# A change to a kernel

A Trainium2 kernel in Tile. Each change is traced through the code before it is run; then its result is given, and at the end why.

## The inputs

From the reference program:

~~~python
D_MODEL = 1024
BATCH = 1
SEQ = 512
DEPTH = 1
D_INNER = 2 * D_MODEL
D_ATTN = D_INNER // 2
D_SSM = D_INNER - D_ATTN
SB_HEAD_DIM = 64
SB_HEADS = D_ATTN // SB_HEAD_DIM
SSM_HEAD_DIM = 64
SSM_HEADS = D_SSM // SSM_HEAD_DIM
SSM_GROUPS = 2
SSM_STATE = 128
CONV_WIDTH = 4
SSD_CHUNK = 128
Q_BLOCK = 128
NORM_EPS = 1e-6
D_XBC = D_SSM + 2 * SSM_GROUPS * SSM_STATE
D_PROJ = 4 * D_ATTN + D_XBC + SSM_HEADS + D_SSM
DT_MIN = 1e-3
DT_MAX = 1e-1
DEPTH_2 = 2
N_MIXERS = 2
RWKV_HEAD = 64
RWKV_HEADS = D_MODEL // RWKV_HEAD
DECAY_LORA = 64
AAA_LORA = 64
MV_LORA = 32
GATE_LORA = 160
GN_EPS = 64e-5
N_RWKV_BRANCHES = 6
ATT_HEADS = 16
QK_HEAD = 64
V_HEAD = 64
Q_LORA = 256
KV_LORA = 128
IDX_HEADS = 8
IDX_DIM = 64
TOPK_MAX = 256
DSA_IN = Q_LORA + KV_LORA + IDX_DIM + IDX_HEADS
REL_BUCKETS = 32
REL_MAX_DIST = 128
D_FF = 2816
CONV_W = 3
DN_ALPHA = (2 * DEPTH_2) ** 0.25
DN_BETA = (8 * DEPTH_2) ** -0.25
LN_EPS = 1e-5
_drawn_inputs = setup_inputs
def setup_inputs(seed=0):
    out = dict(first_inputs(seed))
    for name, value in second_inputs(seed + 1).items():
        if name != "x":
            out[name + "_2"] = value
    return out
def setup_inputs(seed=0):
    import zlib
    import numpy as np
    out = dict(_drawn_inputs(seed))
    spreads = {}
    factors = {'conv_b': 6.389,
     'd_skip': 3.56,
     'rwkv_w1_2': 4.648,
     'rwkv_w2_2': 4.692,
     'rwkv_a0_2': 5.624,
     'rwkv_k_k_2': 8.0,
     'rwkv_k_a_2': 4.902,
     'rwkv_lnx_g_2': 8.0,
     'rwkv_lnx_b_2': 8.0,
     'dsa_q_norm_g_2': 8.0,
     'dsa_kv_norm_g_2': 8.0,
     'dsa_kidx_g_2': 8.0,
     'dsa_kidx_b_2': 8.0,
     'ffn_conv_b_2': 6.081}
    for name, (base, spread) in spreads.items():
        noise = np.random.default_rng([zlib.crc32(name.encode()), seed]).standard_normal(out[name].shape)
        drawn = base * np.exp(spread * noise) if base else spread * noise
        out[name] = jnp.asarray(drawn.astype(out[name].dtype))
    for name, factor in factors.items():
        out[name] = (out[name] * factor).astype(out[name].dtype)
    return out
~~~

## The kernel

This version passes the check below. Parts that the changes do not touch are left out, as marked.

~~~python
import itertools
import math
import re
from contextlib import ExitStack
import numpy as np
import concourse.bass as bass
import concourse.tile as tile
from concourse import mybir
F32 = mybir.dt.float32
F32R = mybir.dt.float32r
BF16 = mybir.dt.bfloat16
I32 = mybir.dt.int32
AF = mybir.ActivationFunctionType
OP = mybir.AluOpType
PSUM = bass.MemoryType.PSUM
# ... lines 16 to 18 left out
T = 512
D = 1024
NB = 4
NEG = -1.0e30
def _constants():
# ... lines 24 to 26 left out
    parts = {
        "ident": (r == c),
        "tri": (r <= c),
        "strict": np.where(c >= r, NEG, 0.0),
        "causal": np.where(c > r, NEG, 0.0),
        "blk": h64,
        "cen": (r == c) - h64 / 64.0,
        "gram": np.where(c < 64, (r % 64) < (c % 64), (r % 64) <= (c % 64)),
        "rst64": np.broadcast_to((np.arange(256) % 64 != 0)[None, :], (128, 256)),
        "two": np.stack([i < 64, i >= 64], axis=1),
# ... lines 37 to 43 stand in the diff
    where, cols, at = {}, [], 0
    for n, a in parts.items():
        where[n] = (at, a.shape[1])
        at += a.shape[1]
        cols.append(np.asarray(a, np.float32))
    return np.ascontiguousarray(np.concatenate(cols, axis=1)), where
CONST, CWHERE = _constants()
def _cols(a):
    a = np.asarray(a)
    a = a.reshape(-1, a.shape[-1] // 128, 128)
    return a.reshape(-1, 128).T
def _cm(w):
    k, m = w.shape
    return np.ascontiguousarray(w.reshape(k // 128, 128, m // 128, 128).transpose(2, 1, 0, 3))
def _tm(w, n=512):
    k, m = w.shape
    return np.ascontiguousarray(w.reshape(k // 256, 2, 128, m // n, n).transpose(3, 0, 2, 1, 4))
def _tm4(w):
    return np.ascontiguousarray(w.reshape(2, 4, 128, -1, 256).transpose(3, 0, 2, 1, 4)).reshape(-1, 2, 128, 1024)
def _pad(a, rows):
    out = np.zeros((rows,) + a.shape[1:], a.dtype)
    out[:a.shape[0]] = a
    return out
# ... lines 67 to 90 left out
class Kern:
    def __init__(self, ctx, tc, io):
        self.ctx, self.tc, self.nc, self.io = ctx, tc, tc.nc, io
        nc = self.nc
        self.nw = 0
        self.wx, self.wt, self.turn_w = None, None, 0
        self.const = ctx.enter_context(tc.tile_pool(name="const", bufs=1))
        self.wp = ctx.enter_context(tc.tile_pool(name="wp", bufs=2))
        self.sm = ctx.enter_context(tc.tile_pool(name="sm", bufs=4))
        self.drp = ctx.enter_context(tc.tile_pool(name="drp", bufs=1, space=DRAM))
        self.pad(self.const, 416)
        self.pad(self.sm, 352)
# ... lines 103 to 105 left out
        self.ident = self.c("ident")
# ... lines 107 to 110 left out
    def constants(self, part):
        nc, n = self.nc, 40
        if part == 0:
            self.ones = self.const.tile([128, 128], F32, name="ones")
            nc.vector.memset(self.ones, 1.0)
            nc.sync.dma_start(self.ident, self.io["cst"][:, :128])
# ... lines 117 to 121 left out
        nc.vector.tensor_copy(self.identb, self.ident)
# ... lines 123 to 128 left out
    def c(self, n):
        a, w = CWHERE[n]
        return self.cst[:, a:a + w]
# ... lines 132 to 134 left out
    def psum(self, **banks):
        assert sum(banks.values()) <= 8
        self.banks, self.turn = banks, 0
# ... lines 138 to 141 left out
    def bank(self, tag):
        tag = tag if tag in self.banks else "w"
        return self.psp.tile([128, 512], F32, name="ps_" + tag, tag=tag, bufs=self.banks[tag])
# ... lines 145 to 147 left out
    def wload(self, src, n=1024):
        raw = self.wp.tile([128, 1024], F32, name="raw", bufs=3)
        self.nc.sync.dma_start(raw[:, :n], src)
        return raw
    def wsplit(self, raw, n=1024, tag=None, eng=None):
        if tag:
            hi = self.wt.tile([128, 512], F32R, name=tag + "h", bufs=1)
            lo = self.wt.tile([128, 512], F32R, name=tag + "l", bufs=1)
        else:
            self.turn_w ^= 1
            pool = self.wx if self.wx and self.turn_w else self.wp
            hi = pool.tile([128, 1024], F32R, name="whi", bufs=2)
            lo = pool.tile([128, 1024], F32R, name="wlo", bufs=2)
        self.nc.scalar.activation(hi[:, :n], raw[:, :n], AF.Copy)
        self.nw += eng is None
        eng = eng or (self.nc.vector if self.nw % 2 else self.nc.gpsimd)
        eng.tensor_sub(lo[:, :n], raw[:, :n], hi[:, :n])
        return hi, lo
    def weight(self, src, n=1024, tag=None, eng=None):
        return self.wsplit(self.wload(src, n), n, tag, eng)
    def split(self, f, hi, lo, eng=None):
        self.nc.vector.tensor_copy(hi, f)
        (eng or self.nc.gpsimd).tensor_sub(lo, f, hi)
    def mm3(self, out, wh, wl, xh, xl, first, last):
        mm = self.nc.tensor.matmul
        return (mm(out, wh, xh, start=first, stop=False), mm(out, wh, xl, start=False, stop=False),
                mm(out, wl, xh, start=False, stop=last))
# ... lines 175 to 178 left out
    def proj_tm(self, w, xs, kn, done, late, tail=None, halves=(0, 1)):
        pm = {(b, n): self.bank("w") for b in range(NB) for n in halves}
# ... lines 181 to 184 left out
        for kk in range(ks):
            for n in halves:
                wt = self.weight(w[n, kk])
# ... lines 188 to 190 left out
        wt = {n: [self.weight(w[n, ks + i]) for i in range(late)] for n in halves}
# ... lines 192 to 205 left out
    def to_cm2(self, pool, b, x, out, gain, bias, eng=None):
# ... lines 207 to 213 left out
        for h in range(2):
# ... lines 215 to 223 left out
            hi, lo = (o[:, h * 4:h * 4 + 4, bs] for o in out)
# ... lines 225 to 242 left out
    def bcast_row(self, src, name, bufs=2):
# ... lines 244 to 248 left out
def stage_in(K, hp, sp, yp):
    nc, tc, io = K.nc, K.tc, K.io
    K.mod = K.const.tile([128, 24], F32, name="mod")
    K.gs = K.const.tile([128, 8], F32, name="gs")
    K.cact = hp.tile([128, D], F32, name="cact")
    xbc = {}
    with tc.tile_pool(name="inp", bufs=1, side="left", reuse_waits="tile") as ip, tc.manual_schedule(engines=ENG | {ET.SP}):
        pm = start(K, hp, ip)
        K.constants(1)
    with tc.tile_pool(name="sc", bufs=1, side="left", reuse_waits="tile") as tp:
# ... lines 259 to 269 left out
        for c in range(4):
            cs = slice(c * 128, (c + 1) * 128)
# ... lines 272 to 274 left out
    K.y = [xbc[m] for m in range(8)]
    return [xbc[8], xbc[9]], [xbc[10], xbc[11]], da, ac_d
def start(K, hp, ip):
    nc, io = K.nc, K.io
# ... lines 279 to 292 left out
    cs = K.sm.tile([128, 8], F32, name="cs")
# ... lines 294 to 305 left out
    sq = ip.tile([128, D], F32, name="sq")
# ... lines 307 to 310 left out
        nc.scalar.activation(sq, xt[b], AF.Square, accum_out=ssq[:, b:b + 1])
# ... lines 312 to 344 left out
    K.h = []
    pm = {t: K.bank("pj") for t in FIRST}
    for m in range(8):
        f = ip.tile([128, T], F32, name="hf", bufs=2)
        nc.vector.scalar_tensor_tensor(f, xT[:, m], K.gs[:, m:m + 1], pb, op0=OP.mult, op1=OP.mult)
        nc.vector.tensor_add(K.mod[:, m:m + 1], K.mod[:, m:m + 1], K.p("b_ada", m))
        hi = hp.tile([128, T], F32R, name=f"hh{m}")
        lo = hp.tile([128, T], F32R, name=f"hl{m}")
        nc.scalar.activation(hi, f, AF.Identity, bias=K.mod[:, m:m + 1])
# ... lines 354 to 377 left out
    nc.vector.scalar_tensor_tensor(w, w, 1.0, K.cact, op0=OP.mult, op1=OP.mult, accum_out=K.mod[:, m:m + 1])
    nc.vector.tensor_add(K.mod[:, m:m + 1], K.mod[:, m:m + 1], K.p("b_ada", m))
def block_one(K, dump):
    nc, tc, io = K.nc, K.tc, K.io
# ... lines 382 to 394 left out
        K.xp_stack = K.ctx.enter_context(ExitStack())
        K.mp = K.xp_stack.enter_context(tc.tile_pool(name="mp", bufs=1, side="left", reuse_waits="tile"))
        K.xp = K.xp_stack.enter_context(tc.tile_pool(name="xp", bufs=1, side="left", reuse_waits="tile"))
        K.xT = K.xp.tile([128, 8, T], F32, name="xT")
        mark(nc, 'mix')
        with K.psum(w=8):
            K.late = mix_out(K, norm, dump)
class Stick:
    def __init__(self, K, op):
        self.K, self.nc, self.op = K, K.nc, op
        K.o = [op.tile([128, T], F32, name=f"o{m}") for m in range(8)]
        self.q, self.k, self.v, self.sg, self.po, self.be, self.at = {}, {}, {}, {}, {}, {}, {}
# ... lines 407 to 418 left out
    def weight(self):
        K = self.K
        if not self.ahead:
            n, m = next(self.next)
            self.ahead.append((n, m, K.weight(K.io["w_" + n][m])))
        w = self.ahead.pop()
        e = next(self.next, None)
        if e is not None:
            self.ahead.append(e + (K.weight(K.io["w_" + e[0]][e[1]]),))
        return w
    def dense(self):
        K, nc = self.K, self.nc
        up, dn = slice(0, 64), slice(64, 128)
        ap, vf = self.ap, None
        for _ in self.order:
# ... lines 434 to 448 left out
            if n in "qk":
# ... lines 450 to 458 left out
                else:
                    lo = self.kl[m % 2]
# ... lines 461 to 480 left out
    def square(self, n, x):
# ... lines 482 to 485 left out
        else:
            sq = self.ap.tile([128, T], F32, name="sq", bufs=2)
# ... lines 488 to 490 left out
        K, nc, ap = self.K, self.nc, self.ap
        mm = nc.tensor.matmul
# ... lines 493 to 514 left out
        K, nc, ap = self.K, self.nc, self.ap
# ... lines 516 to 521 left out
            at = ap.tile([128, T], F32, name="at", bufs=4)
# ... lines 523 to 528 left out
        K, nc, ap = self.K, self.nc, self.ap
# ... lines 530 to 541 left out
        K, nc = self.K, self.nc
# ... lines 543 to 571 left out
        K, nc = self.K, self.nc
# ... lines 573 to 579 left out
def attention(K, op, steps):
    W = Stick(K, op)
    with K.tc.tile_pool(name="att", bufs=1, side="left", reuse_waits="tile") as W.ap:
        with K.tc.manual_schedule(engines=ENG):
            W.walk(steps)
    return W.norm
def mix_out(K, norm, dump):
    nc, tc, io = K.nc, K.tc, K.io
    K.xres = K.drp.tile([T, D], F32, name="xres0")
    with ExitStack() as st:
# ... lines 590 to 623 left out
        def part(b, n, pm, r):
            s = slice(n * 512, (n + 1) * 512)
            t = mp.tile([128, 512], F32, name="mx", bufs=2)
            nc.vector.scalar_tensor_tensor(t, pm, r[:, b:b + 1], gb[:, s], op0=OP.mult, op1=OP.mult)
            return t, s
# ... lines 629 to 631 left out
        def two(b, n, pm):
# ... lines 633 to 679 left out
def conv_silu(K, sp, out, ps, m):
# ... lines 681 to 686 left out
    nc.scalar.activation(sg, out, AF.Sigmoid)
    nc.vector.tensor_mul(out, out, sg)
def ssd(K, sp, bT, cT, da, ac_d):
    nc = K.nc
    mm = nc.tensor.matmul
# ... lines 692 to 700 left out
    for i, (c, g) in enumerate(units):
        cs, hs = slice(c * 128, (c + 1) * 128), slice(g * 8, g * 8 + 8)
# ... lines 703 to 707 left out
        for m in range(4):
            nc.tensor.transpose(px[:, m * 128:(m + 1) * 128], xs[g * 4 + m][:, cs], K.ident)
        mm(pc[:, :128], bT[g][:, cs], cT[g][:, cs], start=True, stop=True)
        if c < 3:
            nc.tensor.transpose(pc[:, 128:256], bT[g][:, cs], K.ident)
# ... lines 713 to 717 left out
        if c < 3:
            bt = sp.tile([128, 128], F32, name="bt")
            nc.scalar.activation(bt, pc[:, 128:256], AF.Copy)
            de = K.sm.tile([128, 8], F32, name="de", bufs=1)
# ... lines 722 to 732 left out
        if c < 3:
            cd = K.sm.tile([128, 8], F32, name="cd", bufs=1)
            nc.vector.tensor_copy(cd, abc[:, :, 127])
        if c:
            nc.gpsimd.tensor_mul(abc, abc, cT[g][:, cs][:, None, :].to_broadcast([128, 8, 128]))
# ... lines 738 to 749 left out
        py = K.bank("sd")
# ... lines 751 to 757 left out
        for mi in range(4):
            m = g * 4 + mi
            nc.vector.scalar_tensor_tensor(xs[m][:, cs], xs[m][:, cs], K.p("d_skip", m),
# ... lines 761 to 763 left out
def ssd_dt(K, sp, pm):
# ... lines 765 to 769 left out
    a = K.sm.tile([16, 1], F32, name="dta")
# ... lines 771 to 778 left out
    for c in range(4):
        cs = slice(c * 128, (c + 1) * 128)
        nc.vector.tensor_tensor_scan(acT[:, cs], K.ones[:16], n[:, cs], 0.0, OP.mult, OP.add)
# ... lines 782 to 785 left out
RC, RL, HT = 8, 64, 256
NKV = 8
NTMP, NAR, NBK, NNT, NVG = 3, 6, 4, 2, 4
H2 = [slice(0, 64), slice(64, 128)]
def rwkv(K):
    nc, tc, io = K.nc, K.tc, K.io
    sr = ExitStack()
    right = lambda n, bufs=1: sr.enter_context(tc.tile_pool(name=n, bufs=bufs, side="right", reuse_waits="tile"))
    lp = right("lp")
    rT = [lp.tile([128, T], F32, name=f"r{m}") for m in range(8)]
    hw = lp.tile([128, T], F32R, name="hw")
# ... lines 797 to 803 stand in the diff
    half = lp.tile([128, 32], F32, name="half")
    K.pad(lp, 256)
    for i, n in enumerate(("k_a", "k_k", "w0", "a0")):
        nc.vector.tensor_scalar(half[:, i * 8:i * 8 + 8], K.p(n, 0, 8), 0.5, None, op0=OP.mult)
    nc.vector.tensor_scalar(omka, half[:, :8], -1.0, 1.0, op0=OP.mult, op1=OP.add)
    kvp = right("kv", NKV)
    xkp = right("xk", 9)
    x1s = ExitStack()
    x1 = x1s.enter_context(tc.tile_pool(name="x1", bufs=1, side="right", reuse_waits="tile")).tile(
        [128, 8, HT + 1], F32, name="x1")
    hid = (hw, ha, hgh, hgl, hgr)
    with K.psum(pj=4, acc=4), tc.tile_pool(name="xx", bufs=1, side="left", reuse_waits="tile") as xp, \
            tc.tile_pool(name="xm", bufs=XM, side="left", reuse_waits="tile") as xmp, \
# ... lines 817 to 820 left out
    with K.psum(kp=1, pj=1, ch=2, db=2, gm=2), \
            tc.tile_pool(name="wk", bufs=1, side="left", reuse_waits="tile") as wk:
        K.wt = wk
        W = Wkv(K, wk, kvp, xkp, x1s, right, rT, kr, xv, x1, omix, hw, ha, hgh, hgl, hgr, omka, half)
# ... lines 825 to 828 left out
class Front:
# ... lines 830 to 833 left out
        self.K, self.nc, self.xp, self.xmp, self.xkp, self.rT, self.kr, self.hid = K, K.nc, xp, xmp, xkp, rT, kr, hid
        self.x1 = x1
        self.xx = xp.tile([128, 8, T], F32, name="xx")
        self.x, self.f, self.w, self.pm = {}, {}, {}, {}
    def tile(self, i, h, m):
        K, nc = self.K, self.nc
        ts = slice(h * HT, (h + 1) * HT)
        if (i, h) == (0, 0):
            self.shift(m, 0)
        x, xx = K.xT[:, m, ts], self.xx[:, m, ts]
        if i < 6:
            f = self.xp.tile([128, HT], F32, name="xf", bufs=4)
            nc.vector.scalar_tensor_tensor(f, xx, K.p("mix", i * 8 + m), x, op0=OP.mult, op1=OP.add)
        else:
            f = x if i == 6 else xx
        pool = self.xkp if i == 2 else self.xmp
        hi = pool.tile([128, HT], F32R, name="xh")
        lo = pool.tile([128, HT], F32R, name="xl")
        if i > 5 and m % 2:
            nc.vector.tensor_copy(hi, f)
        else:
            nc.scalar.activation(hi, f, AF.Copy)
        self.f[i, h, m] = f
        self.x[i, h, m] = hi, lo
    def shift(self, m, h):
        nc, x, xx = self.nc, self.K.xT[:, m], self.xx[:, m]
        lo, hi = h * HT, (h + 1) * HT
        if h == 0:
            nc.vector.tensor_scalar(xx[:, 0:1], x[:, 0:1], -1.0, None, op0=OP.mult)
            lo = 1
        nc.vector.tensor_sub(xx[:, lo:hi], x[:, lo - 1:hi - 1], x[:, lo:hi])
# ... lines 865 to 868 left out
    def lower(self):
        for n, t in enumerate(self.TILES):
            hi, lo = self.x[t]
            (self.nc.vector if t[0] > 1 and n % 2 else self.nc.gpsimd).tensor_sub(lo, self.f.pop(t), hi)
# ... lines 873 to 895 left out
    def weights(self):
        K, nc, io = self.K, self.nc, self.K.io
        for n, k in enumerate([j for j in self.JOBS[:16]] + [(6, 0), (7, 0), (5, 0), (5, 1)]):
            if k[0] == 7:
                r3 = raw.rearrange("p (k c) -> p k c", k=8)
# ... lines 901 to 904 left out
            else:
                raw = K.wload({0: lambda: io["w_r"][k[2], k[1]], 1: lambda: io["w_k3"][k[2], k[1]],
                               6: lambda: io["w_wa"], 5: lambda: io["w_g1"][k[1]]}[k[0]]())
            hi = K.wp.tile([128, 1024], F32R, name="whi", bufs=2)
            lo = K.wp.tile([128, 1024], F32R, name="wlo", bufs=2)
            nc.scalar.activation(hi, raw, AF.Copy)
            yield
            (nc.vector if n % 3 else nc.gpsimd).tensor_sub(lo, raw, hi)
            self.w[k] = hi, lo
            yield
    def dense(self):
        K = self.K
        for i, kk, n in self.JOBS:
            wh, wl = self.w[(i, kk, n) if i < 2 else (i, kk)]
            if i < 2:
                if kk == 0:
                    self.pm[i, n] = [K.bank("acc" if n ^ i else "pj") for _ in range(4)]
                for k in range(2):
                    for m in range(4):
                        s = slice(k * 512 + m * 128, k * 512 + m * 128 + 128)
                        K.mm3(self.pm[i, n][m][:, :HT], wh[:, s], wl[:, s], *self.x[i, 0, 2 * kk + k], kk + k == 0,
# ... lines 926 to 928 left out
            else:
# ... lines 930 to 933 left out
                for k in range(8):
                    s = slice(k * 128, (k + 1) * 128)
                    K.mm3(o, wh[:, s], wl[:, s], *self.x[i, n, k], i != 7 and k == 0, i != 6 and k == 7)
# ... lines 937 to 953 left out
    def hidden(self, i, kk, pm):
        K, nc = self.K, self.nc
        hw, ha, hgh, hgl, hgr = self.hid
        f = self.xp.tile([128, T], F32, name="lf", bufs=1)
        def stacked(out, rs, ot):
            nc.vector.tensor_copy(out[rs], f[rs])
            nc.vector.scalar_tensor_tensor(out[ot], f[rs], 1.0, out[rs], op0=OP.mult, op1=OP.subtract)
        if i == 7:
            for n in range(2):
                hs = slice(n * HT, (n + 1) * HT)
                nc.scalar.activation(f[:64, hs], pm[n][:64, :HT], AF.Tanh)
                nc.scalar.activation(f[64:, hs], pm[n][64:, :HT], AF.Copy)
            stacked(hw, *H2)
            stacked(ha, H2[1], H2[0])
        elif kk == 0:
# ... lines 969 to 976 stand in the diff
    "wtdudut2du2d2ut4uwdt2ut2dt3uteu3dudu2tdu2wut2wdtutu2dudurtdwdtdtdtududu2drt2vtu3d3evdrd2e3r"
)
class Wkv:
    def __init__(self, K, wk, kvp, xkp, x1s, right, rT, kr, xv, *rest):
        self.K, self.wk, self.nc, self.kvp, self.xkp, self.x1s, self.right, self.rT = (K, wk, K.nc, kvp, xkp, x1s, right,
                                                                                      rT)
        (self.x1, self.omix, self.hw, self.ha, self.hgh, self.hgl, self.hgr, self.omka, self.half_) = rest
        self.d, self.S, self.ended = {u: {"kr": kr[u], "r": None} for u in range(4)}, {}, set()
        self.x = {-1: xv}
        io = K.io
# ... lines 987 to 997 left out
    def t(self, n, shape, bufs=2):
        return self.wk.tile(shape, F32, name=n, bufs=bufs)
    def parts(self, f, eng):
        hi = self.xkp.tile([128, HT], F32R, name="xh")
        lo = self.xkp.tile([128, HT], F32R, name="xl")
        self.nc.scalar.activation(hi, f, AF.Copy)
        eng.tensor_sub(lo, f, hi)
        return hi, lo
    def second(self):
        nc, K = self.nc, self.K
        for i in (1, 0, 2):
            self.x[i] = []
            for m in range(8):
# ... lines 1011 to 1017 left out
                self.x[i].append(self.parts(f, nc.gpsimd))
                yield
    def dense(self):
        K, nc = self.K, self.nc
        for n, u in self.jobs:
            x = self.x[-1 if u < 4 else "r kr v".split().index(n)]
            pm = K.bank("kp")
            for j in range(2):
                wh, wl = self.next_weight()
                out = pm[:, j * HT:(j + 1) * HT]
                for k in range(8):
                    s = slice(k * 128, (k + 1) * 128)
                    K.mm3(out, wh[:, s], wl[:, s], *x[k], k == 0, k == 7)
# ... lines 1031 to 1039 left out
    def next_weight(self, more=True):
        def load(n):
            self.nw += 1
            self.ahead.append(self.K.weight(n, eng=self.nc.vector if self.nw % 2 else self.nc.gpsimd))
        if more is not None:
# ... lines 1045 to 1047 left out
        if more is not False:
            n = next(self.srcs, None)
            if n is not None:
                load(n)
        return w if more is not None else None
    def out(self):
        K, nc, io = self.K, self.nc, self.K.io
# ... lines 1055 to 1070 left out
        def norm(b):
            mv = K.sm.tile([128, 2], F32, name="mv")
            nc.vector.bn_aggr(mv, st[b].rearrange("p a b -> p (a b)"))
            v = K.sm.tile([128, 1], F32, name="lnv")
# ... lines 1075 to 1080 left out
        for p in range(8):
            assert p // 2 in self.ended
            x.append(self.parts(self.rT[p][:, :HT], nc.gpsimd))
            yield
        for n in range(4):
            pm = K.bank("kp")
            w = []
            for b in range(2):
                out, bs = pm[:, b * HT:(b + 1) * HT], slice(b * 128, (b + 1) * 128)
                for k in range(8):
# ... lines 1091 to 1095 left out
                    K.mm3(out, x[k][0][:, bs], x[k][1][:, bs], w[k // 4][0][:, s], w[k // 4][1][:, s], k == 0, k == 7)
# ... lines 1097 to 1104 left out
        x, pm = {}, {}
        for n, kk in OUT:
            wh, wl = self.next_weight()
            for k in (2 * kk, 2 * kk + 1):
                if k not in x:
                    assert 4 + k // 2 in self.ended
                    x[k] = self.parts(self.rT[k][:, HT:], nc.vector)
                    yield
                for b in range(2):
# ... lines 1114 to 1116 left out
                    K.mm3(pm[b, n], x[k][0][:, bs], x[k][1][:, bs], wh[:, s], wl[:, s], k == 0, k == 7)
# ... lines 1118 to 1126 left out
        hf, q = divmod(u, 4)
        return (2 * q, 2 * q + 1), slice(hf * HT, (hf + 1) * HT)
    def lora(self, u):
        K, nc, io = self.K, self.nc, self.K.io
        mm = nc.tensor.matmul
        o = self.d[u]
        ps, ts = self.unit(u)
        lh, ll = K.weight(io["w_l2"][u % 4][:, :512], 512, "l2", nc.gpsimd)
        yield
        for i, n, h, b in ((0, "s", self.hw, 16), (1, "a", self.ha, 24)):
            pm = K.bank("pj")
            o[n] = self.t(n, [128, T], 1)
            for j, p in enumerate(ps):
                s = slice((j * 2 + i) * 128, (j * 2 + i + 1) * 128)
                js = slice(j * HT, (j + 1) * HT)
                mm(pm[:, js], lh[:, s], h[:, ts], start=True, stop=False)
                mm(pm[:, js], ll[:, s], h[:, ts], start=False, stop=True)
# ... lines 1144 to 1149 left out
            yield
    def prepare(self, u):
        K, nc = self.K, self.nc
        mm = nc.tensor.matmul
        ps, ts = self.unit(u)
        o = self.d[u]
        sq = []
        for hf, p in enumerate(ps):
            sq.append(self.t("tmp", [128, 256], NTMP))
# ... lines 1159 to 1178 stand in the diff
        c3 = lambda t: t.rearrange("p (c l) -> p c l", l=RL)
        for hf, p in enumerate(ps):
            js = slice(hf * HT, (hf + 1) * HT)
            kr, s = o["kr"][:, js], o["s"][:, js]
            r = self.rT[p][:, ts]
            Pi = s
            nc.vector.tensor_tensor_scan(Pi, K.c("rst64"), s, 0.0, OP.mult, OP.add)
            yield
            P = self.t("P", [128, 256])
# ... lines 1188 to 1190 left out
            e = o["pe", hf] = K.sm.tile([128, 4], F32, name="pend", bufs=8)
            ar = o["ar", hf] = self.t("ar", [128, 4, 2, RL], NAR)
            bk = o["bk", hf] = self.t("bk", [128, 4, 2, RL], NBK)
            nc.vector.scalar_tensor_tensor(ar[:, :, 0, 1:], c3(kr)[:, :, 1:], K.p("k_k", p), c3(P)[:, :, :RL - 1],
                                           op0=OP.mult, op1=OP.mult)
            nc.vector.tensor_scalar(ar[:, :, 0, 0], c3(kr)[:, :, 0], K.p("k_k", p), None, op0=OP.mult)
# ... lines 1197 to 1200 left out
            for h, rs in enumerate(H2):
# ... lines 1202 to 1208 left out
            for h, rs in enumerate(H2):
                nc.gpsimd.tensor_mul(bk[rs, :, 1 - h], c3(k2)[rs], c3(Pi)[rs])
            nc.gpsimd.tensor_mul(ar[:, :, 1, :], c3(r), c3(P))
# ... lines 1212 to 1215 left out
    def pairwise(self, u):
        K, nc = self.K, self.nc
        mm = nc.tensor.matmul
        o = self.d[u]
        rn = o["rn"]
# ... lines 1221 to 1223 left out
        for hf in range(2):
            ar, bk = o["ar", hf], o["bk", hf]
            hs = slice(hf * 4, hf * 4 + 4)
            G = o["G", hf] = self.t("G", [128, 2, 4, RL], NVG)
            pg = [K.bank("gm"), K.bank("gm")]
            for c in range(4):
                for h, rs in enumerate(H2):
                    mm(pg[h][:, c * 128:(c + 1) * 128], c2(bk[rs, c]), c2(ar[rs, c]), start=True, stop=True)
            yield
            g4 = [p.rearrange("p (c l) -> p c l", c=4) for p in pg]
            for h, rs in enumerate(H2):
                nc.vector.tensor_mul(o["NT"][rs, hs], g4[h][rs, :, :64], rn[rs, hs, None].to_broadcast([64, 4, RL]))
            yield
            for h, rs in enumerate(H2):
                ot = H2[1 - h]
                nc.vector.tensor_mul(G[:, h], g4[h][:, :, 64:], K.c("gram")[:, None, 64:].to_broadcast([128, 4, 64]))
# ... lines 1240 to 1243 left out
        for c in range(RC):
            for rs in H2:
                mm(pt[rs, c * 64:(c + 1) * 64], o["ar", c // 4][rs, c % 4, 0], K.ident[rs, rs], start=True, stop=True)
# ... lines 1247 to 1250 left out
        K, nc = self.K, self.nc
# ... lines 1252 to 1281 left out
    def inverse64(self, u):
        K, nc = self.K, self.nc
        mm = nc.tensor.matmul
# ... lines 1285 to 1303 left out
        nc.scalar.activation(Y, c3(pY, 16), AF.Copy, scale=K.c("odd16"))
# ... lines 1305 to 1312 left out
        XT = o["XT"] = self.xt[u % 2]
# ... lines 1314 to 1335 left out
    def fold(self, u):
        K, nc = self.K, self.nc
        mm = nc.tensor.matmul
# ... lines 1339 to 1341 left out
        XT, rn = o["XT"], o["rn"]
        pb = K.bank("db")
        for c in range(RC):
            for rs in H2:
                mm(pb[rs, c * 64:(c + 1) * 64], XT[rs, c], o["aT"][rs, c], start=True, stop=True)
        yield
        W = self.t("W", [128, RC, RL], 1)
        nc.vector.tensor_mul(W, c3(pb), rn[:, :, None].to_broadcast([128, RC, RL]))
        yield
        pb = K.bank("db")
        for c in range(RC):
            for rs in H2:
                mm(pb[rs, c * 64:(c + 1) * 64], XT[rs, c], o["Z"][rs, c], start=True, stop=True)
        yield
        for h, rs in enumerate(H2):
            nc.vector.tensor_mul(o["VU"][rs, h], c3(pb)[rs], rn[rs, :, None].to_broadcast([64, RC, RL]))
        yield
        pb = [K.bank("db"), K.bank("db")]
        for c in range(RC):
            hf, cc = divmod(c, 4)
            for h, rs in enumerate(H2):
                if c1 <= cc < c2:
                    mm(pb[0][rs, c * 64:(c + 1) * 64], W[rs, c], o["BT", hf][rs, cc, rs], start=True, stop=True)
            for h, rs in enumerate(H2):
                mm(pb[1][rs, c * 64:(c + 1) * 64], W[rs, c], o["G", hf][rs, h, cc], start=True, stop=True)
        yield
        for hf in range(2):
            nc.vector.tensor_add(o["ar", hf][:, c1:c2, 0], c3(pb[0])[:, hf * 4 + c1:hf * 4 + c2],
                                 K.c("eye64")[:, None, :].to_broadcast([128, c2 - c1, RL]))
            nc.vector.tensor_add(o["ar", hf][:, :, 1], c3(pb[1])[:, hf * 4:hf * 4 + 4], o["ar", hf][:, :, 1])
        yield
    def half(self, u):
        K, nc = self.K, self.nc
        mm = nc.tensor.matmul
        o = self.d[u]
        ps, ts = self.unit(u)
# ... lines 1378 to 1380 left out
        VU = o["VU"] = self.t("VU", [128, 2, RC, RL])
        pv = K.bank("gm")
        for c in range(RC):
            for h, rs in enumerate(H2):
                mm(pv[H2[1 - h], c * 64:(c + 1) * 64], c3(v)[rs, c], K.c("cen")[rs, rs], start=True, stop=True)
        yield
        for h in range(2):
            nc.scalar.activation(VU[H2[1 - h], h], c3(pv)[H2[1 - h]], AF.Copy)
        yield
        for hf in range(2):
            BT = o["BT", hf] = self.t("BT", [128, 4, 128], NVG)
            pb = K.bank("gm")
            for c in range(4):
                nc.tensor.transpose(pb[:, c * 128:(c + 1) * 128], c2(o["bk", hf][:, c]), K.ident)
            yield
            nc.scalar.activation(BT, pb.rearrange("p (c l) -> p c l", c=4), AF.Copy)
            yield
        pz = K.bank("gm")
        for c in range(RC):
            for h, rs in enumerate(H2):
                ot = H2[1 - h]
                mm(pz[rs, c * 64:(c + 1) * 64], o["Gz"][ot, c], VU[ot, h, c], start=True, stop=True)
# ... lines 1403 to 1406 left out
        pn = K.bank("gm")
        for hf in range(2):
            mm(pn[:, hf * HT:(hf + 1) * HT], K.c("blk"), o["k2", hf], start=True, stop=True)
        yield
        nc.vector.tensor_mul(v, v, pn)
        yield
    def chain(self, u):
        K, nc = self.K, self.nc
        mm = nc.tensor.matmul
        o = self.d[u]
        ps, _ = self.unit(u)
# ... lines 1418 to 1451 stand in the diff
        yield
    def gate(self, u):
# ... lines 1454 to 1467 stand in the diff
        yield
    def tail(self, u):
        K, nc = self.K, self.nc
        mm = nc.tensor.matmul
        o = self.d[u]
        ps, ts = self.unit(u)
        y = o["y"]
        sq = self.t("tl", [128, T], 1)
        nc.scalar.activation(sq, y, AF.Square)
        yield
        pn = K.bank("pj")
        for b in range(NB):
            mm(pn[:, 2 * b:2 * b + 2], sq[:, b * 128:(b + 1) * 128], K.c("two"), start=True, stop=True)
        yield
        var = K.sm.tile([128, 8], F32, name="gnv")
        nc.vector.tensor_scalar(var, pn[:, :8], 1.0 / 64, 64e-5, op0=OP.mult, op1=OP.add)
        r = K.rsqrt(var, 8)
        yield
        rb = self.t("tl", [128, T], 1)
        nc.scalar.activation(rb.rearrange("p (b l) -> p b l", b=8), r[:, :, None].to_broadcast([128, 8, 64]), AF.Copy)
# ... lines 1488 to 1494 stand in the diff
        for j, p in enumerate(ps):
            js = slice(j * HT, (j + 1) * HT)
            nc.scalar.activation(y[:, js], y[:, js], AF.Identity, scale=K.p("lnx_g", p), bias=K.p("lnx_b", p))
        yield
        nc.gpsimd.tensor_add(y, y, o["v"])
        for j, p in enumerate(ps):
            js = slice(j * HT, (j + 1) * HT)
            nc.gpsimd.tensor_mul(self.rT[p][:, ts], y[:, js], o["g"][:, js])
# ... lines 1503 to 1528 left out
ALPHA = math.sqrt(2.0)
class LayerNorm:
    def __init__(self, K, mp, src, li):
        self.K, self.nc, self.mp = K, K.nc, mp
# ... lines 1533 to 1542 left out
    def row(self, name, li, mul=1.0):
# ... lines 1544 to 1555 left out
        K, nc = self.K, self.nc
# ... lines 1557 to 1560 left out
def ln_factors(K, st):
    nc = K.nc
    mv = K.sm.tile([128, 2], F32, name="mv")
    nc.vector.bn_aggr(mv, st)
    v = K.sm.tile([128, 1], F32, name="lnv")
# ... lines 1566 to 1569 left out
def last_ln(K, xhl, w, src, out):
    nc = K.nc
    with K.tc.tile_pool(name="ol", bufs=1, side="left", reuse_waits="tile") as mp:
        N = LayerNorm(K, mp, src, 2)
        go, bo = N.row("ln_g", 3), N.row("ln_b", 3)
        def done(b, n, pm):
            N.add(b, n, pm)
            if n:
                r, v = N.factors(b)
                for h in range(2):
# ... lines 1580 to 1582 left out
                    nc.vector.tensor_mul(x, x, go[:, hs])
# ... lines 1584 to 1587 left out
def ffn_part(K, l, x, pm, w, h, n):
    for k in range(8):
        s, ts = slice(k * 128, (k + 1) * 128), slice(h * HT, (h + n) * HT)
        K.mm3(pm[:, ts], w[0][:, s], w[1][:, s], x[0][:, k, ts], x[1][:, k, ts], k == 0, k == 7)
def ffn_head(K, l, x, turn):
    ahead = {m: (K.wide(), K.weight(K.io["w_up"][l, m])) for m in FIRST_UP[:2]}
    turn(0)
    turn(1)
    ahead |= {m: (K.wide(), K.weight(K.io["w_up"][l, m])) for m in FIRST_UP[2:]}
# ... lines 1597 to 1601 left out
def ffn(K, l, x, ahead):
    nc, tc, io = K.nc, K.tc, K.io
    ah = K.fpool.tile([128, 22, T], F32R, name="ah")
    al = K.fpool.tile([128, 22, T], F32R, name="al")
    with tc.tile_pool(name="ff", bufs=2, side="right", reuse_waits="tile") as fp:
        for i in range(22):
            part = []
# ... lines 1609 to 1626 left out
def bias_rows(K):
    nc, io = K.nc, K.io
    K.bvec = K.drp.tile([16, 384], F32, name="bvec")
    with K.tc.tile_pool(name="db", bufs=1, side="right", reuse_waits="tile") as bp:
        hot = bp.tile([32, 384], F32, name="hot")
        nc.sync.dma_start(hot, io["hot"])
        pm = K.bank("t")
# ... lines 1634 to 1637 left out
def down_in(K, a, base, x, src, close):
    nc, tc, io = K.nc, K.tc, K.io
# ... lines 1640 to 1642 left out
    N = LayerNorm(K, mp, src, 0)
    go, bo = N.row("ln_g", 1, ALPHA), N.row("ln_b", 1, ALPHA)
# ... lines 1645 to 1662 left out
    pm = []
# ... lines 1664 to 1705 left out
class Dsa:
    def __init__(self, K, ap, base, src, hs, wix):
        self.K, self.nc, self.ap, self.base, self.src, self.hs, self.wix = K, K.nc, ap, base, src, hs, wix
        nc, io = K.nc, K.io
# ... lines 1710 to 1719 left out
        self.mask, self.sc, self.k, self.q, self.V, self.L, self.at, self.po, self.do = {}, {}, {}, {}, {}, {}, {}, {}, {}
# ... lines 1721 to 1726 left out
    def weight(self, ahead=1):
        while len(self.raws) <= ahead:
            n = next(self.srcs, None)
            if n is None:
                break
            self.raws.append((self.K.wload(n, n.shape[1]), n.shape[1]))
        return self.K.wsplit(*self.raws.pop(0), eng=self.nc.gpsimd)
    def front(self):
        K, nc = self.K, self.nc
# ... lines 1736 to 1750 left out
        K, nc = self.K, self.nc
# ... lines 1752 to 1763 left out
        K, nc = self.K, self.nc
# ... lines 1765 to 1791 left out
        K, nc = self.K, self.nc
# ... lines 1793 to 1804 left out
        K, nc = self.K, self.nc
        hs = slice(hf * HT, (hf + 1) * HT)
        k = self.ap.tile([128, 4, HT], F32R, name="k", bufs=10)
        pm = K.bank("pj")
# ... lines 1809 to 1818 left out
        K, nc = self.K, self.nc
        hs = slice(hf * HT, (hf + 1) * HT)
        pm = K.bank("pj")
# ... lines 1822 to 1827 left out
        for a, rs in enumerate(H2):
# ... lines 1829 to 1834 left out
        K, nc = self.K, self.nc
# ... lines 1836 to 1846 left out
        K, nc = self.K, self.nc
# ... lines 1848 to 1897 left out
        K = self.K
# ... lines 1899 to 1913 left out
    def second(self):
        K, io = self.K, self.K.io
        def weight(src, n):
            hi, lo = (self.ap.tile([128, 512], F32R, name=n + p) for p in "hl")
            raw = self.ap.tile([128, 512], F32, name="raw2", bufs=2)
            self.nc.sync.dma_start(raw, src)
            self.nc.scalar.activation(hi, raw, AF.Copy)
            self.nc.gpsimd.tensor_sub(lo, raw, hi)
            return hi, lo, 2
# ... lines 1923 to 1931 left out
    def parts(self, bs):
        at = 0
# ... lines 1934 to 1937 left out
    def softmax(self):
        K, nc = self.K, self.nc
        mm = nc.tensor.matmul
        for u, (m, bs) in enumerate(self.UNITS):
# ... lines 1942 to 1944 left out
            for a, rs in enumerate(H2):
                zp = K.bank("z")
                for b, n, at in self.parts(bs):
                    ts = slice(b % 2 * 128, b % 2 * 128 + 128)
# ... lines 1949 to 1958 left out
            for a in range(2):
# ... lines 1960 to 1962 left out
                for i, (b, n, at) in enumerate(self.parts(bs)):
# ... lines 1964 to 1969 left out
                    elif n == 512:
                        two = lambda t: t.rearrange("p (a b) -> p a b", a=2)
# ... lines 1972 to 1992 left out
    def turn(self):
        K, nc = self.K, self.nc
        for u, (m, bs) in enumerate(self.UNITS):
            w = sum(n for _, n, _ in self.parts(bs))
            for a in range(2):
                L = self.L[u, a]
                tp = K.bank("t")
                for c in range(0, w, 128):
                    nc.tensor.transpose(tp[:, c:c + 128], L[:, c:c + 128], K.ident)
                yield
                at = self.ap.tile([128, T], F32, name="at", bufs=4)
# ... lines 2004 to 2009 left out
    def weigh(self):
        K, nc = self.K, self.nc
        for u, (m, bs) in enumerate(self.UNITS):
# ... lines 2013 to 2017 left out
            for b, n, at in self.parts(bs):
                for j in range(b + 1):
                    for a, rs in enumerate(H2):
# ... lines 2021 to 2043 left out
    with K.psum(z=2, t=2, po=1, pj=3), K.tc.tile_pool(name="da", bufs=1, side="left", reuse_waits="tile") as ap:
        A = Dsa(K, ap, base, src, hs, wix)
        mark(K.nc, "dsawalk")
        with K.tc.manual_schedule(engines=ENG):
            A.walk()
    return A
PLIST = [
# ... lines 2051 to 2059 left out
    ("dt_bias", lambda i: _pad(i["dt_bias"][0][:, None], 128)),
    ("a_log", lambda i: _pad(i["a_log"][0][:, None], 128)),
# ... lines 2062 to 2068 left out
    ("r_k", lambda i: _cols(i["rwkv_r_k_2"][0].reshape(-1))),
# ... lines 2070 to 2075 left out
    ("rel_bias", lambda i: _pad(i["rel_bias_2"], 128)),
# ... lines 2077 to 2086 left out
def arrays(i):
# ... lines 2088 to 2090 left out
    out = {
        "cst": CONST,
        "pv": np.concatenate([f(i) for _, f in PLIST], axis=1),
        "x": i["x"][0],
        "w_ada": np.asarray(i["w_ada"][0]).T.reshape(24, 128, 1024),
        "w_xbc": _cm(xbc).reshape(12, 128, 1024)[REST],
        "w_q": _cm(q).reshape(8, 128, 1024), "w_k": _cm(k).reshape(8, 128, 1024),
        "w_v": _cm(v).reshape(8, 128, 1024),
        "w_za": _cm(za).reshape(8, 128, 1024), "w_zs": _cm(zs).reshape(8, 128, 1024),
    }
    tiles = np.concatenate([xbc, dt, np.zeros((1024, 112), np.float32)], axis=1).reshape(8, 128, 13, 128)
    out["w_x1"] = tiles[:, :, FIRST].reshape(8, 128, 896)
    w_out = i["w_out"][0]
    out["w_out1"] = _tm(w_out[:1024]).reshape(2, 4, 128, 1024)
    out["w_out2"] = _tm(w_out[1024:]).reshape(2, 4, 128, 1024)
    rkv = i["rwkv_w_rkv_2"][0]
    for n, w in zip(("w_r2", "w_k2", "w_v2"), rkv):
        out[n] = _cm(w).reshape(8, 128, 1024)
    for n, w in zip(("w_r", "w_k3"), rkv):
        out[n] = _tm(w).reshape(2, 4, 128, 1024)
# ... lines 2111 to 2121 stand in the diff
    out["w_do"] = _tm(i["dsa_w_o_2"][0]).reshape(2, 4, 128, 1024)
    out["w_up"] = np.stack([_cm(w) for w in i["ffn_w_up_2"]]).reshape(2, 44, 128, 1024)
    out["w_dn"] = np.stack([_tm(w) for w in i["ffn_w_down_2"]]).reshape(2, 2, 11, 128, 1024)
    out["w_din"] = _tm(i["dsa_w_in_2"][0], 456).reshape(4, 128, 912)
    out["w_uq"] = _cm(i["dsa_w_uq_2"][0]).reshape(2, 4, 128, 256).transpose(0, 2, 1, 3).reshape(2, 128, 1024)
    out["w_qi"] = _cm(i["dsa_w_qidx_2"][0]).reshape(4, 128, 256).transpose(1, 0, 2).reshape(128, 1024)
    uk = np.asarray(i["dsa_w_uk_2"][0])
    out["w_uk"] = np.concatenate([uk, uk], axis=1).reshape(2, 1024, 128).transpose(0, 2, 1)
    out["w_uv"] = np.asarray(i["dsa_w_uv_2"][0]).transpose(1, 0, 2).reshape(128, 1024)
    out["hot"] = HOT
    out["norm_f"] = i["norm_f_gain"]
    out["ln_g"] = np.asarray(i["ln_g_2"]).reshape(4, 1024)
    out["ln_b"] = np.asarray(i["ln_b_2"]).reshape(4, 1024)
    return {n: np.ascontiguousarray(a) for n, a in out.items()}
def build(tc, io, dump, out):
    with ExitStack() as ctx:
        K = Kern(ctx, tc, io)
# ... lines 2139 to 2143 left out
        def up(l, res, li, old):
# ... lines 2145 to 2148 left out
            with K.psum(pj=2, acc=2, t=4):
                mark(nc, f"up{l}")
                with tc.tile_pool(name="xf", bufs=1, side="left", reuse_waits="tile") as mp:
                    ahead = ffn_head(K, l, x, lambda b: K.to_cm2(mp, b, res[b], x, K.p("ln_g", 8 * li, 8),
                                                                 K.p("ln_b", 8 * li, 8)))
                old.close()
# ... lines 2155 to 2162 left out
        W, old = rwkv(K)
        a, st, fp = up(0, W.res, 0, old)
        with K.psum(w=8):
# ... lines 2166 to 2170 left out
        K.wx = None
        A = attend(K, K.dpool, res, hs, wix)
        a, st, fp = up(1, [(t[:, :512], t[:, 512:]) for t in (A.res[b] for b in range(NB))], 2, base)
        with K.psum(w=8):
# ... lines 2175 to 2177 left out
def kernel(**inputs):
    import concourse.bacc as _bacc
    from concourse.bass_utils import run_bass_kernel_spmd as _run
    arr = arrays({n: np.asarray(a) for n, a in inputs.items()})
    nc = _bacc.Bacc("TRN2", target_bir_lowering=False, num_devices=1, dynamic_dma_scratch_size=4096)
    io = {n: nc.dram_tensor(f"in_{n}_dram", a.shape, mybir.dt.from_np(a.dtype), kind="ExternalInput").ap()
# ... lines 2184 to 2188 left out
    return r.results[0]["out_0_dram"].reshape(1, T, D)
~~~

## The check

Each version is built for the chip and then run in the instruction-level simulator with its race detector on. The run must end, and the outputs must be finite and agree with the reference within bounds. A version can fail by a data race, a semaphore race, a deadlock, NaN or inf, wrong values, a read of memory that it has not written, or a refusal by the build. The simulator fills memory that was never written with NaN and refuses most reads of bytes that still belong to an earlier tile. Tile gives a tile its slot at its first write; tiles of one tag take their slots in the order in which the code first writes them, while other ready work may be reordered; a deadlock over slots is found when the kernel is built. The race detector takes semaphore waits and drains, with what follows from them, as order. Queue order serves between TensorE's matmuls and transposes, except in the row-tile case below; on another engine it does not order a compute instruction's write after an earlier compute instruction's read, whatever the distance. It also counts as data races, when nothing orders them, two engines on one PSUM bank and 32-partition quadrant, reads included; two matmuls from different row tiles of one tiling mode into one bank and quadrant; and two Pool instructions in which different Q7 cores both read or both write the same 16 partitions, the cores being counted from each operand's start partition. A wait on an engine's compute instruction covers its earlier compute instructions. Most reads of SBUF or PSUM bytes last written under another tensor's name are refused, padding included.

## Change 1, to the kernel above

~~~diff
--- before.py
+++ after.py
@@ -37,7 +37,7 @@
     }
     t = np.arange(32)[None, :]
     parts["tri16"] = (t // 16 == r % 32 // 16) & (r % 16 <= t % 16)
-    parts["dup"] = r == c % 64
+    parts["dup"] = r % 64 == c % 64
     parts["eye64"] = (r % 64) == np.arange(64)[None, :]
     parts["own16"] = r % 64 // 16 == np.arange(4)[None, :]
     parts["odd16"] = r % 32 >= 16
@@ -797,7 +797,7 @@
     ha = lp.tile([128, T], F32R, name="ha")
     hgh = lp.tile([128, T], F32R, name="hgh")
     hgl = lp.tile([128, T], F32R, name="hgl")
-    hgr = lp.tile([64, T], F32R, name="hgr")
+    hgr = lp.tile([128, T], F32R, name="hgr")
     omka = lp.tile([128, 8], F32, name="omka")
     omix = lp.tile([128, 24], F32, name="omix")
     nc.vector.tensor_scalar(omix, K.p("mix", 0, 24), -1.0, 1.0, op0=OP.mult, op1=OP.add)
@@ -969,8 +969,11 @@
             nc.scalar.activation(f, pm, AF.Sigmoid)
             K.split(f, hgh, hgl, nc.vector)
         else:
-            nc.scalar.activation(f[:32], pm[:32], AF.Sigmoid)
-            stacked(hgr, slice(0, 32), slice(32, 64))
+            nc.scalar.activation(f, pm, AF.Sigmoid)
+            nc.vector.tensor_copy(hgr, f)
+            for q in (1, 3):
+                rs = slice(q * 32, q * 32 + 32)
+                nc.vector.tensor_sub(hgr[rs], f[rs], hgr[rs])
 FRONT_ORDER = (
     "w2t2ududtuwdtwd2uwtdt2udwud2uwd2tdwdwtud3t2w2dwdurd3wuwd3wd3twd2ueur2drwtd2wer2wur2d2wdtv2trd2wtwud2vdw2"
     "d3uvt2vdudwudvwv2dtdv2wv3utuvdvdtd2vutwvuvd2wdvudtwvutwdudwdvd2wvd2wdrtedwut2ududt2uwtutdtutud2tu2wt2u2t"
@@ -1159,20 +1162,20 @@
             nc.scalar.activation(sq[hf], o["kr"][:, hf * 256:(hf + 1) * 256], AF.Square, scale=K.p("k_k", p))
         yield
         pn = K.bank("gm")
-        for hf in range(2):
-            for c in range(4):
-                cc = hf * 8 + c * 2
-                mm(pn[:64, cc:cc + 2], sq[hf][:, c * 64:(c + 1) * 64], K.c("two"), start=True, stop=True)
-        yield
-        r0 = o["r0"] = K.sm.tile([64, 16], F32, name="rn0")
-        nc.vector.tensor_scalar(r0, pn[:64, :16], -1.0, -1e-24, op0=OP.mult, op1=OP.min)
+        for i in range(4):
+            mm(pn[:, 2 * i:2 * i + 2], sq[i // 2][:, i % 2 * 128:i % 2 * 128 + 128], K.c("two"), start=True, stop=True)
+        yield
+        r0 = o["r0"] = K.sm.tile([128, 8], F32, name="rn0")
+        nc.vector.tensor_scalar(r0, pn[:, :8], -1.0, -1e-24, op0=OP.mult, op1=OP.min)
         nc.vector.reciprocal(r0, r0)
         yield
         rn = o["rn"] = K.sm.tile([128, 8], F32, name="rn")
-        mm(pn[:, 16:32], K.c("dup")[:64], r0, start=True, stop=True)
+        for q, rs in enumerate(H2):
+            mm(pn[:, 16 + q * 8:24 + q * 8], K.c("dup")[rs], r0[rs], start=True, stop=True)
         yield
         for h, rs in enumerate(H2):
-            nc.vector.tensor_copy(rn[rs], pn[rs, 16 + h:32:2])
+            nc.vector.tensor_copy(rn[rs].rearrange("p (i q) -> p i q", q=2),
+                                  pn[rs, 16:32].rearrange("p (q i h) -> p h i q", q=2, h=2)[:, h])
         yield
         o["aT"] = self.t("aT", [128, RC, RL], NNT)
         o["NT"] = self.t("NT", [128, RC, RL], NNT)
@@ -1418,34 +1421,33 @@
         y = o["y"] = self.t("y", [128, T], 1)
         banks = [K.bank("ch"), K.bank("ch")]
         S = [self.S.get(p) for p in ps]
-        def out(j, cc, S):
-            ar, VU, G = o["ar", j], o["VU"], o["G", j]
-            cs = slice(256 + cc * 64, 256 + (cc + 1) * 64)
-            for h, rs in enumerate(H2):
-                mm(banks[j][rs, cs], VU[:, h, j * 4 + cc], G[:, h, cc], start=True, stop=S is None)
-            if S is not None:
-                for rs in H2:
-                    mm(banks[j][rs, cs], S[rs], ar[rs, cc, 1], start=False, stop=True)
         for cc in range(4):
             new = list(S)
-            cs = slice(cc * 64, (cc + 1) * 64)
-            if u < 4 or cc < 3:
-                for j in range(2):
+            go = u < 4 or cc < 3
+            cs, ys = slice(cc * 64, (cc + 1) * 64), slice(256 + cc * 64, 256 + (cc + 1) * 64)
+            for j in range(2):
+                for h, rs in enumerate(H2):
+                    VU = o["VU"][:, h, j * 4 + cc]
+                    if go:
+                        mm(banks[j][rs, cs], o["BT", j][:, cc, rs], VU, start=True, stop=S[j] is None)
+                    mm(banks[j][rs, ys], VU, o["G", j][:, h, cc], start=not go, stop=S[j] is None)
+            for j in range(2):
+                if S[j] is not None:
                     for h, rs in enumerate(H2):
-                        mm(banks[j][rs, cs], o["BT", j][:, cc, rs], o["VU"][:, h, j * 4 + cc],
-                           start=True, stop=S[j] is None)
-                    if S[j] is not None:
-                        for rs in H2:
+                        if go:
                             mm(banks[j][rs, cs], o["ar", j][rs, cc, 0], S[j][rs], start=False, stop=True)
-                yield
+            for j in range(2):
+                if S[j] is not None:
+                    for h, rs in enumerate(H2):
+                        mm(banks[j][rs, ys], S[j][rs], o["ar", j][rs, cc, 1], start=False, stop=True)
+            yield
+            if go:
                 for j, p in enumerate(ps):
                     new[j] = self.t(f"S{p}" if cc == 3 else "S", [128, RL], 1 if cc == 3 else 4)
                     nc.vector.tensor_scalar(new[j], banks[j][:, cs], o["pe", j][:, cc:cc + 1], None, op0=OP.mult)
                 yield
-            for j in range(2):
-                out(j, cc, S[j])
+                yield
             S = new
-            yield
         for j, p in enumerate(ps):
             self.S[p] = S[j]
             nc.scalar.activation(y[:, j * HT:(j + 1) * HT], banks[j][:, 256:], AF.Copy)
@@ -1454,14 +1456,19 @@
         K, nc = self.K, self.nc
         mm = nc.tensor.matmul
         ps, ts = self.unit(u)
-        l2 = K.weight(K.io["w_l2"][u % 4][:, 512:], 512, "l2", nc.gpsimd)
+        raw = K.wload(K.io["w_l2"][u % 4][:, 512:], 512)
+        hi = K.wt.tile([128, 512], F32R, name="l2h", bufs=1)
+        lo = K.wt.tile([128, 512], F32R, name="l2l", bufs=1)
+        nc.scalar.activation(hi, raw[:, :512], AF.Copy)
+        part = lambda t, i, rs=slice(0, 128): t[rs, :512].rearrange("p (j i c) -> p j i c", j=2, i=2)[:, :, i]
+        nc.gpsimd.tensor_sub(part(lo, 0), part(raw, 0), part(hi, 0))
+        nc.gpsimd.tensor_sub(part(hi, 1, H2[1]), part(raw, 1, H2[1]), part(hi, 1, H2[1]))
         yield
         pm = K.bank("pj")
         for j in range(2):
             out, w = pm[:, j * HT:(j + 1) * HT], j * 256
-            K.mm3(out, l2[0][:, w:w + 128], l2[1][:, w:w + 128], self.hgh[:, ts], self.hgl[:, ts], True, False)
-            mm(out, l2[0][:64, w + 128:w + 256], self.hgr[:, ts], start=False, stop=False)
-            mm(out, l2[1][:64, w + 128:w + 256], self.hgr[:, ts], start=False, stop=True)
+            K.mm3(out, hi[:, w:w + 128], lo[:, w:w + 128], self.hgh[:, ts], self.hgl[:, ts], True, False)
+            mm(out, hi[:, w + 128:w + 256], self.hgr[:, ts], start=False, stop=True)
         yield
         g = self.d[u]["g"] = self.t("g", [128, T], 1)
         nc.scalar.activation(g, pm, AF.Copy)
@@ -1488,7 +1495,7 @@
         yield
         pn = K.bank("pj")
         for b in range(NB):
-            mm(pn[:, b * 128:(b + 1) * 128], rb[:, b * 128:(b + 1) * 128], K.ident, start=True, stop=True)
+            nc.tensor.transpose(pn[:, b * 128:(b + 1) * 128], rb[:, b * 128:(b + 1) * 128], K.ident)
         yield
         nc.vector.tensor_mul(y, y, pn)
         yield
@@ -2111,11 +2118,11 @@
     out["w_o4"] = _tm4(i["rwkv_w_o_2"][0])
     wa = np.concatenate([i["rwkv_w1_2"][0], i["rwkv_a1_2"][0]], axis=1)
     out["w_wa"] = _cm(wa).reshape(128, 1024)
-    out["w_g1"] = _cm(_pad(np.asarray(i["rwkv_g1_2"][0]).T, 256).T).reshape(2, 128, 1024)
+    g1 = np.asarray(i["rwkv_g1_2"][0])
+    out["w_g1"] = _cm(np.concatenate([g1[:, :128]] + [g1[:, 128:]] * 4, axis=1)).reshape(2, 128, 1024)
     twice = lambda a: np.concatenate([a, a], axis=0)
     g2 = np.asarray(i["rwkv_g2_2"][0])
-    l2 = [twice(np.asarray(i["rwkv_w2_2"][0])), twice(np.asarray(i["rwkv_a2_2"][0])), g2[:128],
-          _pad(twice(g2[128:]), 128)]
+    l2 = [twice(np.asarray(i["rwkv_w2_2"][0])), twice(np.asarray(i["rwkv_a2_2"][0])), g2[:128], twice(twice(g2[128:]))]
     out["w_l2"] = np.stack(l2, 0).reshape(4, 128, 8, 128).transpose(2, 1, 0, 3)
     out["w_l2"] = out["w_l2"].reshape(4, 2, 128, 2, 256).transpose(0, 2, 3, 1, 4).reshape(4, 128, 1024)
     out["w_o"] = _tm(i["rwkv_w_o_2"][0]).reshape(2, 4, 128, 1024)
~~~

### Trace

1. Hunks in order.
- `dup` becomes `r % 64 == c % 64`: rows 64..127 now hold ones too.
- `hgr` grows from [64,T] to [128,T]; bytes per partition are unchanged.
- `hidden`: Sigmoid on all 128 partitions, full copy to `hgr`, then `tensor_sub` on quadrants 1 and 3.
- `prepare`: 4 matmuls into `pn[:, 0:8]` ("gm" bank), `r0` [128,8], two `dup` matmuls from partitions 0..63 and 64..127, new gather into `rn`.
- `chain`: state and output groups interleaved in the "ch" banks, `start=not go`.
- `gate`: own split under names `l2h`/`l2l`, partial `lo`, in-place `hi`, one matmul fewer for each `j`.
- `tail`: identity matmul becomes `transpose`.
- `arrays`: `w_g1` repeats the last 32 columns four times; `w_l2` repeats `g2[128:]` four times.

2. Gate arithmetic. `w_g1` has 128 + 4×32 = 256 columns, the old padded width. For kk=1 all four quadrants of `pm` hold the same 32 hidden values x. After the copy and the two subs, `hgr` quadrants are [xh, xl, xh, xl]. In `gate`, columns w+128..w+256 of `raw` hold g2[128:] four times; after `tensor_sub(part(hi, 1, H2[1]), ...)` rows 0..63 hold wh, wh and rows 64..127 hold wl, wl. The K=128 matmul sums wh·xh + wh·xl + wl·xh + wl·xl, the same four terms as the two old K=64 matmuls. Values agree.

3. Does `gate` read unwritten `lo`? `part(lo, 0)` writes columns 0..127 and 256..383. `mm3` reads `lo[:, w:w+128]` for w=0 and w=256, exactly those ranges. `hi` is written whole by the activation. `hgr` is written whole by `tensor_copy(hgr, f)`; each sub has both SBUF inputs starting at 32 or both at 96, the same quadrant. The "pj" group runs start, middle, middle, stop, all with 128 rows.

4. The two Pool subs are neighbours. The first has operands starting at partition 0: core k reads partitions 16k..16k+15 of `raw` and `hi`. The second starts at partition 64, so by the check's counting cores 0..3 read partitions 64..127 of `raw` and `hi`, which cores 4..7 read in the first. The columns differ (i=0 against i=1), so the two share partitions but no bytes. The rule as stated names partitions only; whether disjoint columns count, the Trainium skill does not say. This stays a possible race, also of kind B.

5. `prepare`, norms. For i=0..3, the stationary operand is `sq[i//2][:, 128 tokens]`, output `pn[:, 2i:2i+2]`: partition = token in the block, column 2i+h. Block i holds chunks 2i (partitions 0..63) and 2i+1 (64..127), with chunk index hf*4+cc = 2i+q. The `dup` matmul q gives out[c, n] = r0[q*64 + c%64, n] at columns 16+8q+2i+h. The gather reads `(q i h)` as `p h i q` and writes `rn[rs, 2i+q]`. For i=1, q=1, h=0: column 16+8+2 = 26, written to `rn[:, 3]`, chunk 3. For i=3, q=1, h=1: column 31, `rn[:, 7]`. Indices match. Each `start=True` clears bits only, and nothing accumulates here.

6. The two `dup` matmuls: is anything between them? The lines are
`for q, rs in enumerate(H2): mm(pn[:, 16 + q * 8:24 + q * 8], K.c("dup")[rs], r0[rs], start=True, stop=True)`.
Trip q=0: `lhsT` and `rhs` at partitions 0..63, K=64, M=128, row tile 0, output partitions 0..127 of `pn`, columns 16..23. Trip q=1: operands at partitions 64..127, row tile 64, same tile shape, output partitions 0..127 of the same `pn`, columns 24..31. The same bank is written on all four quadrants from two row tiles of one tiling mode. The old code had a single matmul, `K.c("dup")[:64]`, so the pair is new.

7. What orders them? They are issued back to back with no `yield` between. Both read `r0`, produced by one `reciprocal`, so the wait sits on q=0 and q=1 needs no further one. Their columns are disjoint, so no data dependency joins them, and Tile gives two TensorE instructions on one tile queue order only. A VectorE wait on q=0 would not precede q=1, since the `rn` copies come after both. The Trainium skill, "PSUM — Partial Sum Buffer", states that writes from different row tiles of one tiling mode into one bank and quadrant collide and that software must synchronise them. The check lists this case as a data race. For contrast, `pairwise` sends its two row tiles to two banks, `pg[h]`, and `fold` writes `pb[rs, ...]`, disjoint quadrants per row tile. This pair has neither protection, and it occurs in the first `prepare`, u=0.

8. `chain`, written-bits. Per cc with `go`, for bank j and half rs: the state matmul has `start=True` and clears the bank's bits on the two quadrants of rs, then sets `cs`. The output matmul has `start=False`, finds `ys` clear and overwrites. h=1 touches other quadrants. By the written bits alone, the two accumulating loops then add onto `cs` and `ys`, both set. At cc=1 the new start clears bits of cc=0's `ys`, whose group is finished and whose data stays. At u≥4, cc=3, `go` is false and `ys` gets `start=True` itself. At u<4, cc=0, `S[j]` may be None: `cs` and `ys` get a single matmul each. By the written bits alone, the sums are right.

9. `chain`, row tiles. K=128 matmuls have one row tile. The K=64 matmuls use operands at `rs` and write `banks[j][rs, ...]`: row tile 0 to partitions 0..63, row tile 64 to 64..127, disjoint quadrants. The VectorE read of `banks[j][:, cs]` follows all matmuls of that cc, and the next cc's matmuls are ordered after it by Tile's same-bank tracking between engines. Slots of tag "S": 2 per cc, 4 buffers; old `S` is last read in the matmuls preceding the write of `new`, so at most 4 are live. The number of yields per `go` trip is 3 as before; the non-`go` trip has 1 as before.

10. `tail`. The old matmul computed rb_block.T @ I; an fp32 `transpose` of the same 128×128 block into a fp32 bank gives the same result, with columns b*128..b*128+127 each written once before `tensor_mul(y, y, pn)`.

11. Space: `r0` shrinks to 8 columns; `l2h`, `l2l` keep tag, shape and `bufs=1`. No growth.

12. Weighing. Values, initialisation and slots close in steps 2, 3, 5, 9 and 10; step 8 traced the written bits alone. The pair of `dup` matmuls in step 7 is unordered on every schedule and is a listed race; the Pool pair of step 4 is only possible and of the same kind. The forecast is a data race on the "gm" bank `pn` in the first `prepare`.

Verdict before the run: it fails with a data race (chance of passing: 5 in 100).

### Result

The version failed with a data race.

~~~text
PsumBankConflict: PSUM bank conflict (core 0): PE WRITE(ps_gm_6211) and the earlier PE WRITE(ps_gm_6211) both use PSUM bank 1, partitions 0-31, and nothing orders them: the earlier instruction is PE instruction #3130 and engine PE is only synchronized with PE instructions through #3110. PSUM collision: two Tensor Engine matmuls from different row tiles (stationary operands at SBUF partitions 0 and 64, tiling mode 64x128) write the same PSUM bank quadrant (partitions 0-127 and 0-127) without ordering. The PE array runs different row tiles of one tiling mode concurrently; on trn2 this is NRT error 1004 (PSUM_COLLISION) at 4 or more fp32 columns per matmul and silently wrong sums at 1-2 columns.
Prior Instruction I-6247 :  PE Matmult wait:S[DVE_49]>=792 out=[dt.float32@ps_gm_6211_set+16:[[512, 128], [1, 8]]] in=[dt.float32@rn0_6228_set:[[8, 64], [1, 8]], dt.float32@cst_75_set+1186:[[1383, 64], [1, 128]]] start_tensor_calc=True stop_tensor_calc=True tile_size=(64, 128) tile_position=(0, 0) 
Current Instruction I-6248 :  PE Matmult out=[dt.float32@ps_gm_6211_set+24:[[512, 128], [1, 8]]] in=[dt.float32@rn0_6228_set+512:[[8, 64], [1, 8]], dt.float32@cst_75_set+89698:[[1383, 64], [1, 128]]] start_tensor_calc=True stop_tensor_calc=True tile_size=(64, 128) tile_position=(64, 0)  update:S[PE_49]+=11
~~~

## Why change 1 failed

Another version passed the same check. Against the failing version:

~~~diff
--- before.py
+++ after.py
@@ -1168,10 +1168,12 @@
         r0 = o["r0"] = K.sm.tile([128, 8], F32, name="rn0")
         nc.vector.tensor_scalar(r0, pn[:, :8], -1.0, -1e-24, op0=OP.mult, op1=OP.min)
         nc.vector.reciprocal(r0, r0)
+        rq = K.sm.tile([128, 16], F32, name="rnq")
+        for q in range(2):
+            nc.vector.tensor_scalar(rq[:, q * 8:q * 8 + 8], r0, K.c("two")[:, q:q + 1], None, op0=OP.mult)
         yield
         rn = o["rn"] = K.sm.tile([128, 8], F32, name="rn")
-        for q, rs in enumerate(H2):
-            mm(pn[:, 16 + q * 8:24 + q * 8], K.c("dup")[rs], r0[rs], start=True, stop=True)
+        mm(pn[:, 16:32], K.c("dup"), rq, start=True, stop=True)
         yield
         for h, rs in enumerate(H2):
             nc.vector.tensor_copy(rn[rs].rearrange("p (i q) -> p i q", q=2),
@@ -1425,21 +1427,18 @@
             new = list(S)
             go = u < 4 or cc < 3
             cs, ys = slice(cc * 64, (cc + 1) * 64), slice(256 + cc * 64, 256 + (cc + 1) * 64)
-            for j in range(2):
-                for h, rs in enumerate(H2):
-                    VU = o["VU"][:, h, j * 4 + cc]
-                    if go:
-                        mm(banks[j][rs, cs], o["BT", j][:, cc, rs], VU, start=True, stop=S[j] is None)
-                    mm(banks[j][rs, ys], VU, o["G", j][:, h, cc], start=not go, stop=S[j] is None)
-            for j in range(2):
-                if S[j] is not None:
-                    for h, rs in enumerate(H2):
-                        if go:
-                            mm(banks[j][rs, cs], o["ar", j][rs, cc, 0], S[j][rs], start=False, stop=True)
-            for j in range(2):
-                if S[j] is not None:
-                    for h, rs in enumerate(H2):
-                        mm(banks[j][rs, ys], S[j][rs], o["ar", j][rs, cc, 1], start=False, stop=True)
+            VU = lambda j, h: o["VU"][:, h, j * 4 + cc]
+            both = [(j, h, rs) for j in range(2) for h, rs in enumerate(H2)]
+            old = [e for e in both if S[e[0]] is not None]
+            if go:
+                for j, h, rs in both:
+                    mm(banks[j][rs, cs], o["BT", j][:, cc, rs], VU(j, h), start=True, stop=S[j] is None)
+                for j, h, rs in old:
+                    mm(banks[j][rs, cs], o["ar", j][rs, cc, 0], S[j][rs], start=False, stop=True)
+            for j, h, rs in old:
+                mm(banks[j][rs, ys], S[j][rs], o["ar", j][rs, cc, 1], start=True, stop=False)
+            for j, h, rs in both:
+                mm(banks[j][rs, ys], VU(j, h), o["G", j][:, h, cc], start=S[j] is None, stop=True)
             yield
             if go:
                 for j, p in enumerate(ps):
~~~

The fault is the new loop in `prepare`: `mm(pn[:, 16 + q * 8:24 + q * 8], K.c("dup")[rs], r0[rs], start=True, stop=True)`. Trip q=0 (I-6247, offset +16, `tile_position=(0, 0)`) and trip q=1 (I-6248, offset +24, `tile_position=(64, 0)`) are both 64x128 tiles, each writing 8 fp32 columns on partitions 0-127 of the one bank `pn`. I-6247 carries the wait on VectorE for `r0`; I-6248 carries no wait, so only queue order lies between them. The deciding rule comes from the Trainium skill, "PSUM — Partial Sum Buffer": writes from different row tiles of one tiling mode into one bank and quadrant collide, and software must order them. The message states the same. The earlier kernel was safe because it issued one matmul, `K.c("dup")[:64]`.

The repair fills `rq` with `r0` times each column of `K.c("two")`, so columns 0..7 keep rows 0..63, columns 8..15 keep rows 64..127, and the rest is zero. The single `mm(pn[:, 16:32], K.c("dup"), rq, ...)` has 128 rows and yields the same 16 columns. No second row tile remains, so this is a cure.

A chip would be harmed too: that page reports error 1004 from 4 fp32 columns per matmul, and these have 8.

The trace in hindsight. Steps 6 and 7 decided it, and the message names that pair. Step 11 is true: `hi` and `lo` of the new weight split reuse `l2h`/`l2l`, and `r0` goes from 16 to 8 columns; the claim stands on recount, and the other steps' numbers (columns 26 and 31, 3 and 1 yields, 4 live "S" tiles) hold as well. The passing version keeps both Pool subs, so the checker does not report the pair of step 4 there; whether disjoint columns count, that does not settle. The failing version's `chain` order of steps 8 and 9 was replaced, so its values are not run. Step 2 rested on left-out lines that fill `pm`.

To carry over. When one matmul is split into a loop over partition halves of its operands, check where each piece writes: pieces from different row tiles of one tiling mode need different PSUM banks or quadrants, or a wait or an explicit drain that orders them, since disjoint columns and queue order do not separate them.
